# A change to a kernel

A Trainium2 kernel in raw Bass. Each change is traced through the code before it is run; then its result is given, and at the end why.

## The inputs

From the reference program:

~~~python
D_MODEL = 1024
BATCH = 1
SEQ = 512
DEPTH = 1
DEC_BATCH = 8
DEC_SEQ = 1
PAST_LEN = 1024
PAGE_SIZE = 128
D_RNN = D_MODEL
LRU_BLOCKS = 16
LRU_BW = D_RNN // LRU_BLOCKS
CONV_W = 4
LRU_C = 8.0
N_HEADS = 8
HEAD_DIM = 64
N_KV = 2
GROUP = N_HEADS // N_KV
D_Q = N_HEADS * HEAD_DIM
D_KV = N_KV * HEAD_DIM
ROPE_DIM = HEAD_DIM // 4
ROPE_THETA = 500000.0
CMP_LEN = 32
CMP_STRIDE = 16
CMP_HID = 256
SLC_BLOCK = 64
N_SEL = 16
WINDOW = 512
Q_BLOCK = 64
N_EXPERTS = 32
TOP_K = 4
D_FF = D_MODEL
SWIGLU_LIMIT = 7.0
SWIGLU_ALPHA = 1.702
EPS = 1e-6
NEG = -1e30
BIG = 1e30
kernel_name = 'hawk_nsa_moe_step'
~~~

The reference program's inputs, by name, type and shape:

~~~text
x_prompt: float32 [1, 512, 1024]
x_sample: float32 [8, 1, 1024]
page_table: int32 [8, 8]
cache_k_cmp: float32 [1, 80, 128, 2, 64]
cache_v_cmp: float32 [1, 80, 128, 2, 64]
cache_k_slc: float32 [1, 80, 128, 2, 64]
cache_v_slc: float32 [1, 80, 128, 2, 64]
cache_k_win: float32 [1, 8, 512, 2, 64]
cache_v_win: float32 [1, 8, 512, 2, 64]
state_h: float32 [1, 8, 1024]
state_conv: float32 [1, 8, 3, 1024]
g_mix: float32 [1, 1024]
w_in: float32 [1, 1024, 5400]
conv_w: float32 [1, 4, 1024]
conv_b: float32 [1, 1024]
lru_wa: float32 [1, 16, 64, 64]
lru_ba: float32 [1, 16, 64]
lru_wx: float32 [1, 16, 64, 64]
lru_bx: float32 [1, 16, 64]
lru_lambda: float32 [1, 1024]
g_q: float32 [1, 64]
g_k_cmp: float32 [1, 64]
g_k_slc: float32 [1, 64]
g_k_win: float32 [1, 64]
cmp_pos_k: float32 [1, 32, 64]
cmp_w1_k: float32 [1, 32, 64, 256]
cmp_w2_k: float32 [1, 256, 64]
cmp_pos_v: float32 [1, 32, 64]
cmp_w1_v: float32 [1, 32, 64, 256]
cmp_w2_v: float32 [1, 256, 64]
w_proj_a: float32 [1, 1024, 1024]
w_proj_b: float32 [1, 512, 1024]
w_out: float32 [1, 1024, 1024]
g_ffn: float32 [1, 1024]
router_w: float32 [1, 1024, 32]
router_b: float32 [1, 32]
exp_w_up: float32 [1, 32, 1024, 2048]
exp_b_up: float32 [1, 32, 2048]
exp_w_down: float32 [1, 32, 1024, 1024]
exp_b_down: float32 [1, 32, 1024]
~~~

## The kernel

This version passes the check below. Parts that the changes do not touch are left out, as marked.

~~~python
from contextlib import ExitStack
import math
import numpy as np
import concourse.bass as bass
from concourse import mybir
ALU = mybir.AluOpType
ACT = mybir.ActivationFunctionType
AX = mybir.AxisListType.X
F32 = mybir.dt.float32
I32 = mybir.dt.int32
U32 = mybir.dt.uint32
F32R = mybir.dt.float32r
P = 128
D = 1024
KD = D // P
NPR = 512
NSA = 8
NT = NPR + NSA
HN = NT // 2
QT_N = NPR // P
TT = QT_N + 1
PAST = 1024
PAGE = 128
NPG = PAST // PAGE
NPAGES = NSA * NPG
HD = 64
NKV = 2
NG = 4
NH = NKV * NG
NROW = NSA * NH
NHN = NH + 3 * NKV
QC = NH * HD
KVC = 6 * NKV * HD
TC = QC + KVC + 3 * NH
LP = 8
NCH = 32
CHS = PAST // 16
CF = 256
WIN = 512
NE = 32
TOPK = 4
RT = 5
RN = NT // RT
SLOTS = 5 * P
TRASH = NT
SCALE = HD ** -0.5
NEG = -1e30
EPS = 1e-6
LIMIT = 7.0
ALPHA = 1.702
SLOT = 4096
NSLOT = 6
ROUTER_IN = 80
VC = 3 * NKV * HD
class Steps:
    def __init__(self, eng, own):
        self.eng, self.own, self.n, self.last = eng, own, {}, None
    def __call__(self, ins, sem=None):
        sem = self.own if sem is None else sem
        self.n[id(sem)] = self.n.get(id(sem), 0) + 1
        ins.then_inc(sem, 1)
        self.last = (sem, self.n[id(sem)])
    def settle(self):
        self.eng.wait_ge(*self.last)
def ring_plan():
    return [("ar0", 1), ("ag0", 1), ("ar1", 1), ("ag1", 1),
            ("xsk", 2), ("w1k", 1), ("xsv", 2), ("w1v", 1),
            ("kslc", 2), ("vslc", 2), ("kwin", 1), ("vwin", 1),
            ("ga0", 1), ("gb0", 1), ("pa0", 1), ("pb0", 1),
            ("ga1", 1), ("gb1", 1), ("pa1", 1), ("pb1", 1),
            ("wo0", 1), ("wo1", 1)]
def build(nc, d):
    ctx = ExitStack()
    with ctx:
        def sb(name, shape, dt=F32):
            return ctx.enter_context(nc.sbuf_tensor(name, shape, dt))
        def sem(name):
            return ctx.enter_context(nc.semaphore(name))
        def both(name, cols):
            with nc.sbuf_tensor(name, [P, cols], F32) as plain:
                pass
            return plain, ctx.enter_context(nc.sbuf_tensor(name + "_rounded", [P, cols], F32R))
        ring, ring_r = both("ring", NSLOT * SLOT)
        slab, slab_r = both("slab", KD * TC)
# ... lines 85 to 93 left out
        ident = sb("ident", [P, P])
        SMALL = 1670
        small = sb("small", [P, SMALL])
        bank = ctx.enter_context(nc.psum_tensor("bank", [P, 8, 512], F32))
        at = [0]
        def part(n):
            at[0] += n
            assert at[0] <= SMALL
            return small[:, at[0] - n:at[0]]
# ... lines 103 to 129 left out
        ovf = part(2)
# ... lines 131 to 142 left out
        NFRONT = j
        eslot = [(NFRONT + c) % NSLOT for c in range(6)]
        ebase = [16 * loads[s] for s in eslot]
        def chunk(name, n=1):
            s = slot_of[name]
            return ring[:, s * SLOT:(s + n) * SLOT]
        def w8(name):
            return chunk(name).rearrange("p (k n) -> p k n", k=KD)
# ... lines 151 to 153 left out
        A = slab[:, 0:4 * NT].rearrange("p (m t) -> p m t", m=4)
        V = slab[:, 4 * NT:8 * NT].rearrange("p (m t) -> p m t", m=4)
        IX = slab[:, 8 * NT:12 * NT].rearrange("p (m t) -> p m t", m=4)
        Y = slab[:, 12 * NT:20 * NT].rearrange("p (m t) -> p m t", m=KD)
# ... lines 158 to 163 left out
        PR = slab[:, 0:2048].rearrange("p (b h k) -> p b h k", b=2, h=2)
        PT = slab[:, 2048:4096].rearrange("p (b h k) -> p b h k", b=2, h=2)
# ... lines 166 to 180 left out
        OA = [x.rearrange("p (g v e) -> p g v e", g=NG, v=NKV) for x in (qf[:, 576:1088], slab[:, 5120:5632])]
# ... lines 182 to 185 left out
        mb = slab[:, 5200:5200 + NT]
        sq_rows = oT_st[:, 0:D]
        xm = slab[:, 5120:5120 + 3 * D].rearrange("p (b n) -> p b n", b=3)
        tn = slab[:, 8288:8288 + 2048].rearrange("p (b n) -> p b n", b=2)
        kvf = kvraw[:, :, :].rearrange("p t c -> p (t c)")
        tT = kvf[:, 0:KD * P].rearrange("p (k t) -> p k t", k=KD)
        xr = kvf[:, 1024:1024 + 2048].rearrange("p (b n) -> p b n", b=2)
        lg = kvf[:, 3072:3072 + RT * NE].rearrange("p (t e) -> p t e", t=RT)
        oh = kvf[:, 3232:3232 + 4 * NE].rearrange("p (k e) -> p k e", k=4)
        gd = kvf[:, 3360:3360 + NE]
        gdT = kvf[:, 3392:3392 + P]
        rj = kvf[:, 3520:3520 + 128]
        gffn = qf[:, 0:D]
        bdn = qf[0:NE, D:2 * D]
        rw = oT_st[:, 0:0]
        qtf = qT[:, :, :].rearrange("p g t -> p (g t)")
        rwt = qtf[:, 0:KD * NE].rearrange("p (k e) -> p k e", k=KD)
        rcon = qtf[:, 256:256 + 4 * NE + 128 + 8]
        rbias, iota_e, slot_e, tri = rcon[:, 0:32], rcon[:, 32:64], rcon[:, 64:96], rcon[:, 96:96 + RN]
        tokid = rcon[:, 200:200 + RT].bitcast(I32)
        m4 = qtf[:, 520:520 + RT * NE].rearrange("p (t e) -> p t e", t=RT)
        mx8 = qtf[:, 680:680 + RT * 8].rearrange("p (t k) -> p t k", t=RT)
        ix8 = qtf[:, 720:720 + RT * 8].rearrange("p (t k) -> p t k", t=RT)
        ixf = qtf[:, 760:760 + RT * 4].rearrange("p (t k) -> p t k", t=RT)
        gate = qtf[:, 780:780 + RT * 4].rearrange("p (t k) -> p t k", t=RT)
        rs = qtf[:, 800:832]
        posn = qtf[:, 832:832 + RT * NE].rearrange("p (t e) -> p t e", t=RT)
        dst = qtf[:, 992:992 + RT * 4].rearrange("p (t k) -> p t k", t=RT)
        dsti = qtf[:, 1012:1012 + RT * 4].rearrange("p (t k) -> p t k", t=RT)
        pairs = qtf[:, 1032:1032 + RT * 8].rearrange("p (t k x) -> p t k x", t=RT, k=4)
        ohall = xn[:, 0:2, :].rearrange("p k t -> p (k t)")[:, 0:RT * 4 * NE]\
            .rearrange("p (t k e) -> p t k e", t=RT, k=4)
        bup = oT_st[:, D:D + 512].rearrange("p (e c) -> p e c", e=NE)
        GX = [slab[:, b * D:(b + 1) * D] for b in (0, 1)]
        XT = [slab[:, (2 + b) * D:(3 + b) * D].rearrange("p (k t) -> p k t", k=KD) for b in (0, 1)]
        HH, HL = [slab_r[:, (4 + b) * D:(5 + b) * D].rearrange("p (k t) -> p k t", k=KD) for b in (0, 1)]
        HHf = slab_r[:, 4 * D:5 * D].bitcast(F32)
        YR = [slab[:, (6 + b) * D:(7 + b) * D] for b in (0, 1)]
        AA = [slab[:, 8192 + b * 512:8704 + b * 512] for b in (0, 1)]
        UU = [slab[:, 9216 + b * 512:9728 + b * 512] for b in (0, 1)]
        SG = [wide[:, SLOT + b * 512:SLOT + (b + 1) * 512] for b in (0, 1)]
        bu2 = [wide[:, SLOT + 1024 + b * 16:SLOT + 1040 + b * 16] for b in (0, 1)]
        WH = [xn_r[:, 0:SLOT], wide_r[:, 0:SLOT]]
        WHf = [w.bitcast(F32) for w in WH]
        trow = nc.dram_tensor("token_rows", (NT + P, D), F32).ap()
        table = nc.dram_tensor("slot_table", (NE * SLOTS, 2), I32).ap()
        S = {n: sem(n) for n in """
# ... lines 233 to 240 left out
            ga_done pa_done gb_done pb_done sg_ready m_ready
            wo_done router_in xm_ready ss2 rstd2 t_ready t_turned t_copied lg_done ex_in ex_done gd_ready gd_turned
            gd_copied bd_done y0_ready m4_ready pos_done ent_ready table_in scattered bup_in ovf_ready
            xg_in ent_in x_turned xt_ready ring_used up_read sig_ready h_ready hh_ready hl_ready wh_ready wl_ready y_scaled y_added
            outs_done cache_out""".split()}
        x_rows_in, t_out = ([sem(f"{n}{b}") for b in (0, 1)] for n in ("x_rows_in", "t_out"))
        y0_out = [sem(f"y0_out{b}") for b in range(3)]
        x_in, wtok_in = ([sem(f"{n}{c}") for c in range(4)] for n in ("x_in", "wtok_in"))
        ring_in = [sem(f"ring_in{i}") for i in range(NSLOT)]
# ... lines 250 to 260 left out
        def halves(pair, n=HN):
            return bank[:, 2 * pair:2 * pair + 2, 0:n]
        def expert_slot(c):
            return ring[:, eslot[c] * SLOT:(eslot[c] + 1) * SLOT]
        def expert_slot_low(c):
            return ring_r[:, eslot[c] * SLOT:(eslot[c] + 1) * SLOT]
        def split(x):
            return x.rearrange("p (h t) -> p h t", h=2)
        def fraction(k):
            return P if k < QT_N else NSA
# ... lines 271 to 277 left out
        before = {}
# ... lines 279 to 285 left out
        def some_pages(eng, dst, pool, signal, first, n):
            with eng.Fori(first // 4, (first + n) // 4) as i:
                rows = [eng.value_load(pagetab[0:1, bass.ds(4 * i + u, 1)].bitcast(I32), min_val=0, max_val=d["n_phys"] - 1)
                        for u in range(4)]
                for u, page in enumerate(rows):
                    eng.dma_start(dst[:, bass.ds((4 * i + u) * P, P)], pool[bass.ds(page * P, P), :]).then_inc(signal, 16)
        @block.sync
        def _(sp):
# ... lines 294 to 297 left out
            def slots_free(name):
                for other in dict.fromkeys(before[name]):
                    sp.wait_ge(*frees[other])
            def load(name, src):
                slots_free(name)
                sp.dma_start(chunk(name)[:, 0:src.shape[1]], src).then_inc(ring_in[slot_of[name]], 16)
            def load_pages(name, pool, signal, pages=NPAGES):
                slots_free(name)
                some_pages(sp, chunk(name, 2), pool, signal, 0, pages)
# ... lines 307 to 336 left out
            def expert_chunk(e, c):
                dst = ring[:, eslot[c] * SLOT:(eslot[c] + 1) * SLOT]
                if c < 4:
                    q = order[c]
                    src = d["w_up"][bass.ds(e * D, D), q * 512:(q + 1) * 512].rearrange("(k p) n -> p k n", p=P)
                    dst = dst.rearrange("p (k n) -> p k n", k=KD)
                else:
                    src = d["w_down"][bass.ds(e * D + (c - 4) * 512, 512), :].rearrange("(f p) n -> p f n", p=P)
                    dst = dst.rearrange("p (f n) -> p f n", f=4)
                sp.dma_start(dst, src).then_inc(ring_in[eslot[c]], 16)
# ... lines 347 to 349 left out
            with sp.Fori(1, NE) as e:
                for c in range(6):
                    sp.wait_ge(S["ring_used"], 6 * e + c - 5)
                    expert_chunk(e, c)
            sp.wait_ge(S["ovf_ready"], 1)
            most = sp.value_load(ovf[0:1, 1:2].bitcast(I32), min_val=0, max_val=NT)
            with sp.If(most > P):
# ... lines 357 to 362 left out
        def _(pe):
            mm = pe.matmul
            def two_halves(pair, lhsT, rhs, first, last):
                for h in (0, 1):
                    r = mm(bank[:, 2 * pair + h, 0:HN], lhsT, rhs[:, h * HN:(h + 1) * HN], start=first, stop=last)
                return r
# ... lines 369 to 452 left out
            def hidden_prompt(v):
                w1 = chunk(("w1k", "w1v")[v]).rearrange("p (x l f) -> p x l f", x=2, l=LP)
                pe.wait_ge(S["xp_ready"], v + 1)
                for f in range(2):
                    if v or f:
                        pe.wait_ge(S["ghp_raw"], 2 * v + f)
                    for x in range(2):
                        for l in range(LP):
                            r = mm(bank[:, 6, 66 * x:66 * x + 66], w1[:, x, l, f * P:(f + 1) * P], xp[:, v, l, :],
                                   start=l == 0, stop=l == LP - 1)
                    r.then_inc(S["cp_done"], 1)
# ... lines 464 to 559 left out
            R = slice(0, NROW)
# ... lines 561 to 624 left out
            for m in range(KD):
                c = slice((m % 4) * P, (m % 4 + 1) * P)
                for x, (name, done, ks) in enumerate((("ga", "ga_done", KD), ("pa", "pa_done", KD),
# ... lines 628 to 645 left out
                    if m == 0 and x == 0:
                        pe.wait_ge(S["smp_dve"], 7)
                        pe.transpose(bank[0:HD, 7, 0:NROW], oS[R, :], ident[R, R]).then_inc(S["smp_pe"], 1)
            def out_rows(t):
                if t >= 2:
                    pe.wait_ge(S["xm_ready"], t - 1)
                for h in range(2):
                    w = w8(f"wo{h}")
                    if t == 0:
                        pe.wait_ge(ring_in[slot_of[f"wo{h}"]], count_of[f"wo{h}"])
                    for k in range(KD):
                        r = mm(bank[0:RN, 6 * (t % 2) + h, :], mT[:, k, t * RN:(t + 1) * RN], w[:, k, :],
                               start=k == 0, stop=k == KD - 1)
                r.then_inc(S["wo_done"], 1)
            def places(t):
                pe.wait_ge(S["m4_ready"], t + 1)
                if t == RT - 1:
                    pe.wait_ge(S["ent_ready"], t)
                for u in range(t + 1):
                    lhs = tri if u == t else onesm[:, 0:RN]
                    r = mm(bank[0:RN, 5, P:P + NE], lhs[0:RN, :], m4[0:RN, u, :], start=u == 0, stop=u == t)
                if t == RT - 1:
                    for u in range(RT):
                        r = mm(bank[0:RN, 5, P + NE:P + 2 * NE], onesm[0:RN, 0:RN], m4[0:RN, u, :],
                               start=u == 0, stop=u == RT - 1)
                r.then_inc(S["pos_done"], 1)
            def turn_tile(t):
                pe.wait_ge(S["t_ready"], t + 1)
                if t >= 2:
                    pe.wait_ge(S["y0_ready"], t - 1)
                for k in range(KD):
                    r = pe.transpose(bank[:, 2 + k // 4, (k % 4) * P:(k % 4) * P + RN], tn[0:RN, t % 2, k * P:(k + 1) * P],
                                     ident[0:RN, 0:RN])
                r.then_inc(S["t_turned"], 1)
            def logits(t):
                pe.wait_ge(S["t_copied"], t + 1)
                if t >= 1:
                    pe.wait_ge(S["m4_ready"], t)
                for k in range(KD):
                    r = mm(bank[0:RN, 4, t * NE:(t + 1) * NE], tT[:, k, 0:RN], rwt[:, k, :], start=k == 0, stop=k == KD - 1)
                r.then_inc(S["lg_done"], 1)
            def turn_gates(t):
                pe.wait_ge(S["gd_ready"], t + 1)
                pe.wait_ge(S["ent_ready"], t + 1)
                if t == RT - 1:
                    pe.wait_ge(S["ovf_ready"], 1)
                pe.transpose(bank[0:NE, 5, 0:RN], gd[0:RN, :], ident[0:RN, 0:RN]).then_inc(S["gd_turned"], 1)
            def down_biases(t):
                pe.wait_ge(S["gd_copied"], t + 1)
                if t == RT - 1:
                    pe.wait_ge(S["y0_ready"], t)
                for h in range(2):
                    r = mm(bank[0:RN, 2 + h, :], gdT[0:NE, 0:RN], bdn[:, h * 512:(h + 1) * 512], start=True, stop=True)
                r.then_inc(S["bd_done"], 1)
            pe.wait_ge(S["m_ready"], KD)
            for t in range(RT + 2):
                if t < RT:
                    out_rows(t)
                if t == 1:
                    pe.wait_ge(S["router_in"], ROUTER_IN)
                if t >= 2:
                    places(t - 2)
                if 1 <= t <= RT:
                    turn_tile(t - 1)
                if 2 <= t < RT:
                    turn_gates(t - 2)
                if 1 <= t <= RT:
                    logits(t - 1)
                if t >= RT:
                    turn_gates(t - 2)
                if t >= 2:
                    down_biases(t - 2)
            def turn_rows(n, par):
                pe.wait_ge(S["xg_in"], 16 * n + 16)
                pe.wait_ge(S["xt_ready"], n + 1)
                for k in range(KD):
                    r = pe.transpose(bank[:, 6 + k // 4, (k % 4) * P:(k % 4 + 1) * P], GX[par][:, k * P:(k + 1) * P], ident[:, :])
                r.then_inc(S["x_turned"], 1)
            def block_of(n, par, following):
                for c in range(4):
                    pe.wait_ge(ring_in[eslot[c]], 16 * n + 16 + ebase[c])
                    if c == 0:
                        pe.wait_ge(S["xt_ready"], n + 2)
                    pe.wait_ge(S["up_read"], 4 * n + c + 1)
                    w = ring[:, eslot[c] * SLOT:(eslot[c] + 1) * SLOT].rearrange("p (k n) -> p k n", k=KD)
                    for f in range(4):
                        for k in range(KD):
                            r = mm(bank[:, c, f * P:(f + 1) * P], w[:, k, f * P:(f + 1) * P], XT[par][:, k, :],
                                   start=k == 0, stop=k == KD - 1)
                    r.then_inc(S["ring_used"], 1)
                for c in (4, 5):
                    pe.wait_ge(S["wl_ready"], 2 * n + c - 3)
                    pe.wait_ge(S["hl_ready"], 2 * n + c - 3)
                    if c == 4:
                        pe.wait_ge(S["y_scaled"], n + 1)
                    elif following:
                        turn_rows(n + 1, 1 - par)
                    wl = expert_slot_low(c).rearrange("p (f n) -> p f n", f=4)
                    wh = WH[c - 4].rearrange("p (f n) -> p f n", f=4)
                    for f in range(4):
                        k = 4 * (c - 4) + f
                        for h in range(2):
                            cols = slice(h * 512, (h + 1) * 512)
                            for x, (a, w) in enumerate(((HH, wh), (HH, wl), (HL, wh))):
                                r = mm(bank[:, 4 + h, :], a[:, k, :], w[:, f, cols],
                                       start=k == 0 and x == 0, stop=k == KD - 1 and x == 2)
                    r.then_inc(S["ring_used"], 1)
# ... lines 753 to 759 left out
            block_of(NE - 1, 1, False)
            pe.wait_ge(S["ovf_ready"], 1)
            most = pe.value_load(ovf[0:1, 1:2].bitcast(I32), min_val=0, max_val=NT)
            with pe.If(most > P):
                with pe.Fori(0, NE) as e:
# ... lines 765 to 768 left out
        def _(act):
# ... lines 770 to 780 left out
            def turned_queries(t):
                act.wait_ge(S["qk_turned"], t + 1)
                m = fraction(t)
                fn(qT[:, :, t * P:t * P + m], bank[:, 6, 0:NG * m].rearrange("p (g n) -> p g n", g=NG), ACT.Copy)\
                    .then_inc(S["qk_act"], 1)
            for t in range(TT):
# ... lines 787 to 790 left out
                fn(kvraw[0:m, t, 0:512], bank[0:m, b + 1, :], ACT.Copy)
                fn(kvraw[0:m, t, 512:792], bank[0:m, b + 2, 0:280], ACT.Copy).then_inc(S["tok_copied"], 1)
                act.wait_ge(S["ss_ready"], t + 1)
                fn(rsq[0:m, t, :], ssq[0:m, t, :], ACT.Sqrt, scale=1.0 / HD, bias=eps1[0:m, 0:1]).then_inc(S["rs_root"], 1)
                if t >= 1:
                    turned_queries(t - 1)
            def gates_of(m):
                j = m % 4
                act.wait_ge(S["r_done"], m + 1)
                if m >= 4:
                    act.wait_ge(S["y_ready"], j + 1)
                fn(split(A[:, j, :]), halves(2), ACT.Tanh, scale=0.5, bias=hb[:, 0, m:m + 1]).then_inc(S["th_ready"], 1)
                act.wait_ge(S["i_done"], m + 1)
                fn(split(IX[:, j, :]), halves(3), ACT.Tanh, scale=0.5, bias=hb[:, 1, m:m + 1]).then_inc(S["ti_ready"], 1)
# ... lines 805 to 818 left out
            for m in range(KD):
# ... lines 820 to 823 left out
                fn(xpp[:, m % 2, 3 + HN:3 + NPR], bank[:, 1, 0:NPR - HN], ACT.Copy)
                fn(xps[:, m, :, 3], bank[:, 1, NPR - HN:HN], ACT.Copy).then_inc(S["ar_copied"], 1)
                if m == 0:
                    turned_queries(TT - 1)
# ... lines 828 to 835 left out
            def part_copies(v):
                for u in range(4 * v, 4 * v + 4):
                    act.wait_ge(S["cs_done"], u + 1)
                    if u >= 2:
                        act.wait_ge(S["gh_raw"], u - 1)
                    else:
                        act.wait_ge(S["y_ready"], KD)
                    fn(p1c[:, u % 2, :], bank[:, 2 * (u % 3) + 1, :], ACT.Copy).then_inc(S["p1_copied"], 1)
            def prompt_parts(v):
                for f in range(2):
                    act.wait_ge(S["cp_done"], 2 * v + f + 1)
                    act.wait_ge(S["gh_raw"], 4 * v + 4)
                    if v or f:
                        act.wait_ge(S["ghp_raw"], 2 * v + f)
                    fn(p1c[:, 0, 0:66], bank[:, 6, 66:132], ACT.Copy).then_inc(S["pp_copied"], 1)
            def gelus(v):
                act.wait_ge(S["ghp_raw"], 2 * v + 2)
                for f in range(2):
                    bias = cbias[:, 2 * v + f:2 * v + f + 1]
                    fn(ghp[:, v, f, :], ghp[:, v, f, :], ACT.Gelu_apprx_tanh, bias=bias)
                    x = gh[:, v, f, :, :]
                    fn(x, x, ACT.Gelu_apprx_tanh, bias=bias).then_inc(S["gh_gelu"], 1)
# ... lines 858 to 884 left out
            def turned(i):
                kind, qt, b, g = items[i]
                act.wait_ge(S["att_pa"], i + 1)
                if kind == "out":
                    fn(oT[:, :, qt * P:(qt + 1) * P], bank[:, 4, :].rearrange("p (g t) -> p g t", g=NG), ACT.Copy)\
                        .then_inc(S["att_ta"], 1)
                    return
                if i >= 2:
                    act.wait_ge(S["att_pv"], n_v[i - 2])
                if kind == "cmp":
                    fn(PT[:, i % 2, 0, 0:256], bank[:, 4, 0:256], ACT.Copy).then_inc(S["att_ta"], 1)
                else:
                    n = (qt + 1) * P
                    fn(PT[:, i % 2, :, 0:n], bank[:, 4:6, 0:n], ACT.Copy).then_inc(S["att_ta"], 1)
            act.wait_ge(S["ck_done"], 2)
            fn(ckT[:, :], bank[:, 0, :], ACT.Copy)
            fn(cv[:, :, :], bank[:, 2, :].rearrange("p (t c) -> p t c", t=4), ACT.Copy).then_inc(S["ck_act"], 1)
            act.wait_ge(S["ck_copied"], 2 * NG)
            exponentials(0)
            R = slice(0, NROW)
# ... lines 905 to 917 left out
                else:
                    src, out = bank[R, 5, 1:WIN], sw[R, 1:WIN]
                fn(out, src, ACT.Exp, scale=SCALE, bias=stat[R, 8:9], accum_out=stat[R, 9:10]).then_inc(S["smp_act"], 1)
            for m in range(KD):
                for x, done in ((0, "ga_done"), (1, "gb_done")):
                    act.wait_ge(S[done], m + 1)
                    if m >= 1:
                        act.wait_ge(S["m_ready"], m)
                    fn(split(sg[:, x, :]), halves(2 * x), ACT.Tanh, scale=0.5).then_inc(S["sg_ready"], 1)
            for t in range(RT + 2):
                if 1 <= t <= RT:
                    act.wait_ge(S["t_turned"], t)
                    if t >= 2:
                        act.wait_ge(S["lg_done"], t - 1)
                    fn(tT[:, :, 0:RN], bank[:, 2:4, :].rearrange("p b (k t) -> p (b k) t", k=4)[:, :, 0:RN], ACT.Copy)\
                        .then_inc(S["t_copied"], 1)
                if t >= 2:
                    act.wait_ge(S["gd_turned"], t - 1)
                    if t >= 3:
                        act.wait_ge(S["bd_done"], t - 2)
                    fn(gdT[0:NE, 0:RN], bank[0:NE, 5, 0:RN], ACT.Copy).then_inc(S["gd_copied"], 1)
                if t < RT:
                    act.wait_ge(S["xm_ready"], t + 1)
                    fn(sq_rows[0:RN, :], xm[0:RN, t % 3, :], ACT.Square, accum_out=stat[0:RN, 0:1]).then_inc(S["ss2"], 1)
                    act.wait_ge(S["ss2"], t + 1)
                    fn(stat[0:RN, 1:2], stat[0:RN, 0:1], ACT.Sqrt, scale=1.0 / D, bias=eps1[0:RN, 0:1]).then_inc(S["rstd2"], 1)
                if 1 <= t <= RT:
                    act.wait_ge(S["ex_in"], t)
                    x = ixf[0:RN, t - 1, :]
                    fn(x, x, ACT.Exp, bias=stat[0:RN, 2:3], accum_out=stat[0:RN, 3:4]).then_inc(S["ex_done"], 1)
            act.sem_inc(S["xt_ready"], 1)
            act.sem_inc(S["y_scaled"], 1)
            def turned_rows(n, par):
                act.wait_ge(S["x_turned"], n + 1)
                fn(XT[par][:, :, :], bank[:, 6:8, :].rearrange("p b (k t) -> p (b k) t", k=4), ACT.Copy)\
                    .then_inc(S["xt_ready"], 1)
            def block_of(n, par, following):
                for hf in range(2):
                    act.wait_ge(S["up_read"], 4 * n + 2 * hf + 5)
                    fn(SG[hf], AA[hf], ACT.Sigmoid, scale=ALPHA).then_inc(S["sig_ready"], 1)
                    if hf == 0:
                        act.wait_ge(ring_in[eslot[4]], 16 * n + 16 + ebase[4])
                        fn(WH[0], expert_slot(4), ACT.Copy).then_inc(S["wh_ready"], 1)
                    act.wait_ge(S["h_ready"], 2 * n + hf + 1)
                    fn(HH[:, 4 * hf:4 * hf + 4, :].rearrange("p f t -> p (f t)"), UU[hf], ACT.Copy)\
                        .then_inc(S["hh_ready"], 1)
                    if hf == 0:
                        act.wait_ge(ring_in[eslot[5]], 16 * n + 16 + ebase[5])
                        fn(WH[1], expert_slot(5), ACT.Copy).then_inc(S["wh_ready"], 1)
                if following:
                    turned_rows(n + 1, 1 - par)
                act.wait_ge(S["ring_used"], 6 * n + 6)
                fn(YR[par].rearrange("p (b n) -> p b n", b=2), bank[:, 4:6, :], ACT.Copy, scale=entf[par][:, 1:2])\
                    .then_inc(S["y_scaled"], 1)
            turned_rows(0, 0)
# ... lines 973 to 976 left out
            block_of(NE - 1, 1, False)
            act.wait_ge(S["ovf_ready"], 1)
            most = act.value_load(ovf[0:1, 1:2].bitcast(I32), min_val=0, max_val=NT)
            with act.If(most > P):
                with act.Fori(0, NE) as e:
# ... lines 982 to 985 left out
        def _(dve):
            v = nc.vector
            mine = Steps(dve, S["dve_steps"])
            def one(ins, sem=None):
                mine(ins, sem)
                mine.settle()
            one(v.memset(eps1[:, :], EPS))
            dve.wait_ge(S["small_in"], 16)
            one(v.tensor_scalar(lt[:, 0, :], lruv[:, :, 7], -1.0, None, ALU.mult))
            one(v.tensor_tensor(lt[:, 0, :], lt[:, 0, :], lruv[:, :, 7], ALU.max))
            v.tensor_scalar(negc[:, :, :], cmask[:, :, :], 1.0, -NEG, ALU.subtract, ALU.mult).then_inc(S["lam_ready"], 1)
            dve.wait_ge(S["x_root"], 1)
# ... lines 998 to 1019 left out
            def turned_keys(t):
                dve.wait_ge(S["qk_turned"], t + 1)
                m = fraction(t)
                v.tensor_copy(kT[:, :, t * P:t * P + m], bank[:, 7, 0:3 * m].rearrange("p (b n) -> p b n", b=3))\
                    .then_inc(S["qk_dve"], 1)
# ... lines 1025 to 1066 left out
            def gated_input(m):
                dve.wait_ge(S["ti_ready"], m + 1)
                x = IX[:, m % 4, :]
                one(v.scalar_tensor_tensor(x, x, 1.0, xc[:, m % 2, :], ALU.add, ALU.mult))
# ... lines 1071 to 1102 left out
            def prompt_rows(vv):
                src = kT[:, 0, 0:NPR] if vv == 0 else bank[:, 7, :]
                src = src.rearrange("p (c l two) -> p two l c", c=NCH, l=LP)
                for kv in range(2):
                    for l2 in range(2):
                        mine(v.tensor_copy(xp[l2 * HD:(l2 + 1) * HD, vv, :, kv * NCH:(kv + 1) * NCH],
                                           src[kv * HD:(kv + 1) * HD, l2, :, :]))
                one(v.tensor_copy(xp[:, vv, :, 64:66], posc[:, vv, :, :]), S["xp_ready"])
# ... lines 1111 to 1211 left out
            def sample_queries():
                one(v.memset(qbd[:, :], 0.0))
                one(v.memset(qz[:, :], 0.0))
                for kv in range(NKV):
                    r0 = slice(kv * HD, (kv + 1) * HD)
                    one(v.tensor_copy(qbd[r0, :].rearrange("p (n g v) -> p v g n", n=NSA, g=NG)[:, kv, :, :], qT[r0, :, NPR:NT]))
                for n in range(NSA):
                    one(v.tensor_copy(qz[:, n * (NROW + NH):n * (NROW + NH) + NH], qbd[:, n * NH:(n + 1) * NH]),
                        S["smp_dve"] if n == NSA - 1 else None)
# ... lines 1221 to 1232 left out
            R = slice(0, NROW)
            def sel(x, m, w):
                return x.rearrange("p (a o) -> p a o", o=1).to_broadcast([NROW, m, w])
# ... lines 1236 to 1272 left out
            def branch_turned(b, tiles):
                dve.wait_ge(S["smp_act"], 3 - b)
                w, wn = stat[R, 17 + b:18 + b], stat[R, 19 + b:20 + b]
                one(v.tensor_tensor(w, stat[R, 9:10], stat[R, 12:13], ALU.add))
                one(v.reciprocal(w, w))
                one(v.tensor_tensor(w, w, stat[R, 1 + b:2 + b], ALU.mult))
                one(v.tensor_tensor(wn, w, stat[R, 12:13], ALU.mult))
                dve.wait_ge(S["smp_pe"], 8 - 2 * b)
                one(v.tensor_copy(pt[:, 0:tiles * NROW], bank[:, 6, 0:tiles * NROW]), S["smp_dve"])
            def branch_out(b):
                dve.wait_ge(S["smp_pe"], 9 - 2 * b)
                x = sw2[R, :].rearrange("p (a e) -> p a e", e=HD)
                one(v.tensor_tensor(x.rearrange("p (b a) e -> p b a e", b=2), bank[R, 2 - 2 * b:4 - 2 * b, :].rearrange("p b (a e) -> p b a e", e=HD),
                                    sel16[R, :].rearrange("p (b a o) -> p b a o", b=2, o=1).to_broadcast([NROW, 2, 8, HD]), ALU.mult))
                one(v.tensor_reduce(sw2o[R, :], sw2[R, :].rearrange("p (a e) -> p e a", e=HD), AX, ALU.add))
                one(v.scalar_tensor_tensor(oS[R, :], vn[:, b, :], stat[R, 19 + b:20 + b], oS[R, :], ALU.mult, ALU.add))
                one(v.scalar_tensor_tensor(oS[R, :], sw2o[R, :], stat[R, 17 + b:18 + b], oS[R, :], ALU.mult, ALU.add), S["smp_dve"])
# ... lines 1290 to 1326 left out
            N = slice(0, RN)
            def residual(t):
                dve.wait_ge(S["wo_done"], t + 1)
                dve.wait_ge(x_rows_in[t % 2], 16 * (t // 2 + 1))
                if t >= 3:
                    dve.wait_ge(y0_out[t % 3], 16)
                b = 6 * (t % 2)
                one(v.scalar_tensor_tensor(xm[N, t % 3, :].rearrange("p (h n) -> p h n", h=2), bank[N, b:b + 2, :], 0.5,
                                           xr[N, t % 2, :].rearrange("p (h n) -> p h n", h=2), ALU.mult, ALU.add), S["xm_ready"])
            def normalise(t):
                dve.wait_ge(S["rstd2"], t + 1)
                one(v.reciprocal(stat[N, 4:5], stat[N, 1:2]))
                if t >= 2:
                    dve.wait_ge(t_out[t % 2], 16 * (t // 2))
                    dve.wait_ge(S["t_turned"], t - 1)
                if t == 0:
                    dve.wait_ge(S["router_in"], ROUTER_IN)
                one(v.scalar_tensor_tensor(tn[N, t % 2, :], xm[N, t % 3, :], stat[N, 4:5], gffn[N, :], ALU.mult, ALU.mult),
                    S["t_ready"])
            def choose(t):
                dve.wait_ge(S["lg_done"], t + 1)
                one(v.tensor_tensor(lg[N, t, :], bank[N, 4, t * NE:(t + 1) * NE], rbias[N, :], ALU.add))
                one(v.max(mx8[N, t, :], lg[N, t, :]))
                mine(v.tensor_scalar(stat[N, 2:3], mx8[N, t, 0:1], -1.0, None, ALU.mult))
                one(v.tensor_copy(ixf[N, t, :], mx8[N, t, 0:4]), S["ex_in"])
                one(v.max_index(ix8[N, t, :].bitcast(U32), mx8[N, t, :], lg[N, t, :]))
                one(v.tensor_copy(rs[N, 0:4], ix8[N, t, 0:4].bitcast(U32)))
                for k in range(TOPK):
                    mine(v.tensor_scalar(ohall[N, t, k, :], iota_e[N, :], rs[N, k:k + 1], None, ALU.is_equal))
                mine.settle()
                one(v.tensor_reduce(m4[N, t, :], ohall[N, t, :, :].rearrange("p k e -> p e k"), AX, ALU.add), S["m4_ready"])
                dve.wait_ge(S["ex_done"], t + 1)
                one(v.reciprocal(stat[N, 5:6], stat[N, 3:4]))
                one(v.tensor_scalar(gate[N, t, :], ixf[N, t, :], stat[N, 5:6], None, ALU.mult))
                if t >= 1:
                    dve.wait_ge(S["gd_turned"], t)
                one(v.tensor_scalar(gd[N, :], ohall[N, t, 0, :], gate[N, t, 0:1], None, ALU.mult))
                for k in range(1, TOPK):
                    one(v.scalar_tensor_tensor(gd[N, :], ohall[N, t, k, :], gate[N, t, k:k + 1], gd[N, :], ALU.mult, ALU.add),
                        S["gd_ready"] if k == TOPK - 1 else None)
            def places(t):
                dve.wait_ge(S["pos_done"], t + 1)
                one(v.tensor_tensor(posn[N, t, :], bank[N, 5, P:P + NE], slot_e[N, :], ALU.add))
                x = ohall[N, t, :, :]
                one(v.tensor_tensor(x, x, posn[N, t, :].rearrange("p (o e) -> p o e", o=1).to_broadcast([RN, 4, NE]), ALU.mult))
                mine(v.tensor_copy(pairs[N, t, :, 0].bitcast(I32), tokid[N, t:t + 1].to_broadcast([RN, 4])))
                mine(v.tensor_copy(pairs[N, t, :, 1], gate[N, t, :]))
                one(v.tensor_reduce(dst[N, t, :], x, AX, ALU.add))
                one(v.tensor_copy(dsti[N, t, :].bitcast(I32), dst[N, t, :]), S["ent_ready"])
            def first_rows(t):
                dve.wait_ge(S["bd_done"], t + 1)
                x = xm[N, t % 3, :].rearrange("p (h n) -> p h n", h=2)
                one(v.tensor_tensor(x, x, bank[N, 2:4, :], ALU.add), S["y0_ready"])
            for t in range(RT + 2):
                if t < RT:
                    residual(t)
                if t >= 2:
                    places(t - 2)
                if t == RT + 1:
                    one(v.tensor_reduce(ovf[N, 0:1], bank[N, 5, P + NE:P + 2 * NE], AX, ALU.max))
                    one(v.tensor_copy(ovf[N, 1:2].bitcast(I32), ovf[N, 0:1]), S["ovf_ready"])
                if t < RT:
                    normalise(t)
                if 1 <= t <= RT:
                    choose(t - 1)
                if t >= 2:
                    first_rows(t - 2)
            dve.wait_ge(S["bup_in"], 16)
            dve.sem_inc(S["up_read"], 4)
            def block_of(n, e, par):
                one_bias = bu2[par]
                v.tensor_copy(one_bias, bup[:, bass.ds(e, 1), :].rearrange("p o c -> p (o c)")).then_inc(S["bias_ready"], 1)
                dve.wait_ge(S["bias_ready"], n + 1)
                for hf in range(2):
                    dve.wait_ge(S["ring_used"], 6 * n + 2 * hf + 1)
                    for f in range(4):
                        c = 4 * hf + f
                        r = v.tensor_scalar(AA[hf][:, f * P:(f + 1) * P], bank[:, 2 * hf, f * P:(f + 1) * P],
                                            one_bias[:, c:c + 1], LIMIT, ALU.add, ALU.min)
                    r.then_inc(S["up_read"], 1)
                    dve.wait_ge(S["ring_used"], 6 * n + 2 * hf + 2)
                    for f in range(4):
                        c = KD + 4 * hf + f
                        r = v.tensor_scalar(UU[hf][:, f * P:(f + 1) * P], bank[:, 2 * hf + 1, f * P:(f + 1) * P],
                                            one_bias[:, c:c + 1], LIMIT, ALU.add, ALU.min)
                    r.then_inc(S["up_read"], 1)
                    dve.wait_ge(S["up_read"], 4 * n + 2 * hf + 6)
                    v.tensor_scalar(UU[hf], UU[hf], -LIMIT, 1.0, ALU.max, ALU.add).then_inc(S["u_ready"], 1)
                    dve.wait_ge(S["u_ready"], 2 * n + hf + 1)
                    v.tensor_tensor(UU[hf], UU[hf], AA[hf], ALU.mult).then_inc(S["ua_ready"], 1)
                    dve.wait_ge(S["ua_ready"], 2 * n + hf + 1)
                    dve.wait_ge(S["sig_ready"], 2 * n + hf + 1)
                    v.tensor_tensor(UU[hf], UU[hf], SG[hf], ALU.mult).then_inc(S["h_ready"], 1)
                    dve.wait_ge(S["hh_ready"], 2 * n + hf + 1)
                    half = slice(4 * hf, 4 * hf + 4)
                    v.tensor_tensor(HL[:, half, :].rearrange("p f t -> p (f t)"), UU[hf],
                                    HHf[:, hf * 512:(hf + 1) * 512], ALU.subtract).then_inc(S["hl_ready"], 1)
                    if hf == 0:
                        for c in (4, 5):
                            dve.wait_ge(S["wh_ready"], 2 * n + c - 3)
                            v.tensor_tensor(expert_slot_low(c), expert_slot(c), WHf[c - 4], ALU.subtract).then_inc(S["wl_ready"], 1)
            with dve.Fori(0, NE // 2) as pair:
                block_of(2 * pair, 2 * pair, 0)
                block_of(2 * pair + 1, 2 * pair + 1, 1)
            dve.wait_ge(S["ovf_ready"], 1)
            most = dve.value_load(ovf[0:1, 1:2].bitcast(I32), min_val=0, max_val=NT)
            with dve.If(most > P):
                with dve.Fori(0, NE) as e:
# ... lines 1435 to 1437 left out
        def _(pool):
            dma = pool.dma_start
            dma(ident[:, :], d["ident"]).then_inc(S["ident_in"], 16)
            dma(pagetab[0:1, :].bitcast(I32), d["pages"]).then_inc(S["page_in"], 16)
            dma(gain.rearrange("p h c -> p (h c)"), d["gains"]).then_inc(S["gains_in"], 16)
            pool.wait_ge(S["qk_ready"], TT)
# ... lines 1444 to 1471 left out
            dma(tokid, d["tokid"]).then_inc(S["router_in"], 16)
            def first_rows_out(t):
                pool.wait_ge(S["y0_ready"], t + 1)
                dma(d["y"][t * RN:(t + 1) * RN, :], xm[0:RN, t % 3, :]).then_inc(y0_out[t % 3], 16)
            pool.wait_ge(S["kv_out"], 16 * (TT + 1))
            for t in range(2):
                dma(xr[0:RN, t, :], d["x_rows"][t * RN:(t + 1) * RN, :]).then_inc(x_rows_in[t], 16)
            pool.wait_ge(S["m_ready"], KD)
            dma(bup.rearrange("p e c -> p (e c)"), d["b_up"]).then_inc(S["bup_in"], 16)
            pool.wait_ge(S["table_in"], 48)
            for t in range(RT + 2):
                if t < RT:
                    pool.wait_ge(S["t_ready"], t + 1)
                    dma(trow[t * RN:(t + 1) * RN, :], tn[0:RN, t % 2, :]).then_inc(t_out[t % 2], 16)
                if t + 2 < RT:
                    dma(xr[0:RN, t % 2, :], d["x_rows"][(t + 2) * RN:(t + 3) * RN, :]).then_inc(x_rows_in[t % 2], 16)
                if t >= 2:
                    pool.wait_ge(S["ent_ready"], t - 1)
                    for k in range(TOPK):
                        pool.indirect_dma_start(out=table, out_offset=bass.IndirectOffsetOnAxis(ap=dsti[0:RN, t - 2, k:k + 1].bitcast(U32), axis=0),
                                                in_=pairs[0:RN, t - 2, k, :].bitcast(I32), in_offset=None)\
                            .then_inc(S["scattered"], 16)
                    if t < RT + 1:
                        first_rows_out(t - 2)
            pool.wait_ge(S["scattered"], 16 * RT * TOPK)
            for b in (0, 1):
                pool.wait_ge(t_out[b], 16 * ((RT + 1 - b) // 2))
            def gather(n, par, row):
                dma(ent[par][:, :], table[bass.ds(row, P), :]).then_inc(S["ent_in"], 16)
                pool.wait_ge(S["ent_in"], 16 * n + 16)
                pool.sem_inc(S["pool_steps"], 1)
                pool.indirect_dma_start(out=GX[par][:, :], out_offset=None, in_=trow[:, :],
                                        in_offset=bass.IndirectOffsetOnAxis(ap=ent[par][:, 0:1].bitcast(U32), axis=0))\
                    .then_inc(S["xg_in"], 16)
            def add_rows(n, par):
                pool.wait_ge(S["y_scaled"], n + 2)
                pool.sem_inc(S["pool_steps"], 1)
                pool.indirect_dma_start(out=d["y"][:, :], out_offset=bass.IndirectOffsetOnAxis(ap=ent[par][:, 0:1].bitcast(U32), axis=0),
                                        in_=YR[par], in_offset=None, compute_op=ALU.add).then_inc(S["y_added"], 16)
                pool.wait_ge(S["y_added"], 16 * n + 16)
            gather(0, 0, 0)
            first_rows_out(RT - 1)
            for b in range(3):
                pool.wait_ge(y0_out[b], 16 * ((RT + 2 - b) // 3))
            gather(1, 1, SLOTS)
            with pool.Fori(0, NE // 2 - 1) as pair:
                for b in range(2):
                    add_rows(2 * pair + b, b)
                    gather(2 * pair + (b + 2), b, (2 * pair + (b + 2)) * SLOTS)
            add_rows(NE - 2, 0)
            add_rows(NE - 1, 1)
            pool.wait_ge(S["ovf_ready"], 1)
            most = pool.value_load(ovf[0:1, 1:2].bitcast(I32), min_val=0, max_val=NT)
            with pool.If(most > P):
                with pool.Fori(0, NE) as e:
# ... lines 1527 to 1530 left out
def _constants():
# ... lines 1532 to 1534 left out
    c["causal"] = np.where(k <= q, 0.0, NEG).astype(f)
    c["ident"] = np.eye(P, dtype=f)
    cm = np.zeros((P, QT_N, 32), f)
    for t in range(QT_N):
# ... lines 1539 to 1559 left out
    c["iota16"] = np.tile(np.arange(16, dtype=f), (P, 1))
    n, ch = np.arange(512) // CHS, np.arange(512) % CHS
    c["smask"] = np.where((n[None, :] == rn[:, None]) & (ch < CHS - 1)[None, :], 0.0, NEG).astype(f)
    c["rcon"] = np.concatenate([np.tile(np.arange(NE, dtype=f), (P, 1)), np.tile(np.arange(NE, dtype=f) * SLOTS, (P, 1)),
# ... lines 1564 to 1568 left out
def _layouts(x):
# ... lines 1570 to 1588 left out
    def cols(a):
        k = a.shape[0] // P
        return a.reshape(k, P, 2, 512).transpose(2, 1, 0, 3).reshape(2, P, k * 512)
# ... lines 1592 to 1609 left out
    gains = np.concatenate([np.tile(x["g_q"][0], NH)] + [np.tile(x[n][0], NKV) for n in ("g_k_cmp", "g_k_slc", "g_k_win")])
# ... lines 1611 to 1643 left out
_OUTPUTS = {"y": (NT + P, D), "o_kv": (NT, KVC), "o_kwin": (P, NSA, WIN), "o_vwin": (NSA, WIN, P),
            "o_h": (P, KD, 9), "o_pconv": (P, KD, 3), "o_sconv": (P, KD, NSA, 4)}
def kernel(**inputs):
# ... lines 1647 to 1650 left out
    d = {n: nc.dram_tensor("in_" + n, a.shape, mybir.dt.from_np(a.dtype), kind="ExternalInput").ap() for n, a in arrays.items()}
    d |= {n: nc.dram_tensor("out_" + n, s, F32, kind="ExternalOutput").ap() for n, s in _OUTPUTS.items()}
# ... lines 1653 to 1670 left out
~~~

## The check

Each version is built for the chip and then run in the instruction-level simulator with its race detector on. The run must end, and the outputs must be finite and agree with the reference within bounds. A version can fail by a data race, a semaphore race, a deadlock, NaN or inf, wrong values, a read of memory that it has not written, or a refusal by the build. The simulator fills memory that was never written with NaN and refuses most reads of bytes that still belong to an earlier tile.

## Change 1, to the kernel above

~~~diff
--- before.py
+++ after.py
@@ -192,9 +192,8 @@
         xr = kvf[:, 1024:1024 + 2048].rearrange("p (b n) -> p b n", b=2)
         lg = kvf[:, 3072:3072 + RT * NE].rearrange("p (t e) -> p t e", t=RT)
         oh = kvf[:, 3232:3232 + 4 * NE].rearrange("p (k e) -> p k e", k=4)
-        gd = kvf[:, 3360:3360 + NE]
+        gd = [kvf[:, 3360:3360 + NE], kvf[:, 3520:3520 + NE]]
         gdT = kvf[:, 3392:3392 + P]
-        rj = kvf[:, 3520:3520 + 128]
         gffn = qf[:, 0:D]
         bdn = qf[0:NE, D:2 * D]
         rw = oT_st[:, 0:0]
@@ -687,9 +686,9 @@
             def turn_gates(t):
                 pe.wait_ge(S["gd_ready"], t + 1)
                 pe.wait_ge(S["ent_ready"], t + 1)
-                if t == RT - 1:
+                if t >= RT - 2:
                     pe.wait_ge(S["ovf_ready"], 1)
-                pe.transpose(bank[0:NE, 5, 0:RN], gd[0:RN, :], ident[0:RN, 0:RN]).then_inc(S["gd_turned"], 1)
+                pe.transpose(bank[0:NE, 5, 0:RN], gd[t % 2][0:RN, :], ident[0:RN, 0:RN]).then_inc(S["gd_turned"], 1)
             def down_biases(t):
                 pe.wait_ge(S["gd_copied"], t + 1)
                 if t == RT - 1:
@@ -703,7 +702,7 @@
                     out_rows(t)
                 if t == 1:
                     pe.wait_ge(S["router_in"], ROUTER_IN)
-                if t >= 2:
+                if 2 <= t <= RT:
                     places(t - 2)
                 if 1 <= t <= RT:
                     turn_tile(t - 1)
@@ -711,6 +710,8 @@
                     turn_gates(t - 2)
                 if 1 <= t <= RT:
                     logits(t - 1)
+                if t == RT:
+                    places(RT - 1)
                 if t >= RT:
                     turn_gates(t - 2)
                 if t >= 2:
@@ -924,6 +925,11 @@
                     if m >= 1:
                         act.wait_ge(S["m_ready"], m)
                     fn(split(sg[:, x, :]), halves(2 * x), ACT.Tanh, scale=0.5).then_inc(S["sg_ready"], 1)
+            def turned_gates(t):
+                act.wait_ge(S["gd_turned"], t + 1)
+                if t >= 1:
+                    act.wait_ge(S["bd_done"], t)
+                fn(gdT[0:NE, 0:RN], bank[0:NE, 5, 0:RN], ACT.Copy).then_inc(S["gd_copied"], 1)
             for t in range(RT + 2):
                 if 1 <= t <= RT:
                     act.wait_ge(S["t_turned"], t)
@@ -931,11 +937,8 @@
                         act.wait_ge(S["lg_done"], t - 1)
                     fn(tT[:, :, 0:RN], bank[:, 2:4, :].rearrange("p b (k t) -> p (b k) t", k=4)[:, :, 0:RN], ACT.Copy)\
                         .then_inc(S["t_copied"], 1)
-                if t >= 2:
-                    act.wait_ge(S["gd_turned"], t - 1)
-                    if t >= 3:
-                        act.wait_ge(S["bd_done"], t - 2)
-                    fn(gdT[0:NE, 0:RN], bank[0:NE, 5, 0:RN], ACT.Copy).then_inc(S["gd_copied"], 1)
+                if 2 <= t < RT:
+                    turned_gates(t - 2)
                 if t < RT:
                     act.wait_ge(S["xm_ready"], t + 1)
                     fn(sq_rows[0:RN, :], xm[0:RN, t % 3, :], ACT.Square, accum_out=stat[0:RN, 0:1]).then_inc(S["ss2"], 1)
@@ -945,6 +948,8 @@
                     act.wait_ge(S["ex_in"], t)
                     x = ixf[0:RN, t - 1, :]
                     fn(x, x, ACT.Exp, bias=stat[0:RN, 2:3], accum_out=stat[0:RN, 3:4]).then_inc(S["ex_done"], 1)
+                if t >= RT:
+                    turned_gates(t - 2)
             act.sem_inc(S["xt_ready"], 1)
             act.sem_inc(S["y_scaled"], 1)
             def turned_rows(n, par):
@@ -1358,11 +1363,12 @@
                 dve.wait_ge(S["ex_done"], t + 1)
                 one(v.reciprocal(stat[N, 5:6], stat[N, 3:4]))
                 one(v.tensor_scalar(gate[N, t, :], ixf[N, t, :], stat[N, 5:6], None, ALU.mult))
-                if t >= 1:
-                    dve.wait_ge(S["gd_turned"], t)
-                one(v.tensor_scalar(gd[N, :], ohall[N, t, 0, :], gate[N, t, 0:1], None, ALU.mult))
+                if t >= 2:
+                    dve.wait_ge(S["gd_turned"], t - 1)
+                g = gd[t % 2][N, :]
+                one(v.tensor_scalar(g, ohall[N, t, 0, :], gate[N, t, 0:1], None, ALU.mult))
                 for k in range(1, TOPK):
-                    one(v.scalar_tensor_tensor(gd[N, :], ohall[N, t, k, :], gate[N, t, k:k + 1], gd[N, :], ALU.mult, ALU.add),
+                    one(v.scalar_tensor_tensor(g, ohall[N, t, k, :], gate[N, t, k:k + 1], g, ALU.mult, ALU.add),
                         S["gd_ready"] if k == TOPK - 1 else None)
             def places(t):
                 dve.wait_ge(S["pos_done"], t + 1)
@@ -1380,15 +1386,16 @@
             for t in range(RT + 2):
                 if t < RT:
                     residual(t)
-                if t >= 2:
+                if 2 <= t <= RT:
                     places(t - 2)
-                if t == RT + 1:
-                    one(v.tensor_reduce(ovf[N, 0:1], bank[N, 5, P + NE:P + 2 * NE], AX, ALU.max))
-                    one(v.tensor_copy(ovf[N, 1:2].bitcast(I32), ovf[N, 0:1]), S["ovf_ready"])
                 if t < RT:
                     normalise(t)
                 if 1 <= t <= RT:
                     choose(t - 1)
+                if t == RT:
+                    places(RT - 1)
+                    one(v.tensor_reduce(ovf[N, 0:1], bank[N, 5, P + NE:P + 2 * NE], AX, ALU.max))
+                    one(v.tensor_copy(ovf[N, 1:2].bitcast(I32), ovf[N, 0:1]), S["ovf_ready"])
                 if t >= 2:
                     first_rows(t - 2)
             dve.wait_ge(S["bup_in"], 16)
@@ -1491,7 +1498,7 @@
                         pool.indirect_dma_start(out=table, out_offset=bass.IndirectOffsetOnAxis(ap=dsti[0:RN, t - 2, k:k + 1].bitcast(U32), axis=0),
                                                 in_=pairs[0:RN, t - 2, k, :].bitcast(I32), in_offset=None)\
                             .then_inc(S["scattered"], 16)
-                    if t < RT + 1:
+                    if t < RT:
                         first_rows_out(t - 2)
             pool.wait_ge(S["scattered"], 16 * RT * TOPK)
             for b in (0, 1):
@@ -1510,6 +1517,7 @@
                                         in_=YR[par], in_offset=None, compute_op=ALU.add).then_inc(S["y_added"], 16)
                 pool.wait_ge(S["y_added"], 16 * n + 16)
             gather(0, 0, 0)
+            first_rows_out(RT - 2)
             first_rows_out(RT - 1)
             for b in range(3):
                 pool.wait_ge(y0_out[b], 16 * ((RT + 2 - b) // 3))
~~~

### Trace

**Step 1. The hunks, in order.**
- H1: `gd` becomes two [P,32] views, `kvf[:, 3360:3392]` and `kvf[:, 3520:3552]`; the name `rj` goes.
- H2: PE `turn_gates` waits on `ovf_ready` for t = 3 and 4 and reads `gd[t % 2]`; bank 5.
- H3, H4: PE calls `places(4)` at t = 5, after `logits(4)`, instead of at t = 6; bank 5, columns 128:192.
- H5 to H7: ACT gets `turned_gates`; trips 2 to 4 keep its place, trips 5 and 6 move it behind the Exp.
- H8: DVE `choose` writes `gd[t % 2]` and waits for `gd_turned` t-1 from t = 2.
- H9: DVE `places(4)` and the `ovf` reduce move to t = 5, behind `choose(4)`.
- H10, H11: Pool no longer issues `first_rows_out(3)` at t = 5; it issues it after `gather(0, 0, 0)`.

**Step 2. H1, the new bytes.** `kvraw` has at least 5·792 = 3960 columns, from the writes `kvraw[0:m, t, 512:792]` with t up to 4, so 3520:3552 lies inside. `gdT` ends at 3520, so there is no overlap with it. Are old reads of those columns finished? DVE reaches `choose` only after `residual(0)`, which waits for `x_rows_in`; Pool issues that load after `kv_out` reaches 16·(TT+1). PE's attention work precedes `wo_done`. Any use of `rj` in left-out lines is not visible, and none appears in the printed ones.

**Step 3. H8, reuse of gd.** t = 0 and t = 1 write different buffers without a wait. t = 2 waits `gd_turned` ≥ 1, so `turn_gates(0)` has read buffer 0. t = 3 waits for 2, covering buffer 1. t = 4 waits for 3, covering `turn_gates(2)`. Each write follows the read of its own buffer. The four accumulating operations go through `one`, which settles each time.

**Step 4. Is the new trip 5 a cycle?**
- PE at t = 5: `places(3)`, `turn_tile(4)`, `logits(4)`, `places(4)`, `turn_gates(3)`, `down_biases(3)`.
- DVE: `places(3)` needs `pos_done` 4; `choose(4)` needs `lg_done` 5, `ex_done` 5 and `gd_turned` 3; then `places(4)`, `ovf`, `first_rows(3)`.
- ACT: copy of tile 4 to `tT`, then Exp on `ex_in` 5, then `turned_gates(3)`.

`turn_tile(4)` needs `t_ready` 5, which DVE's `normalise(4)` gave at t = 4, and `y0_ready` 3, from `first_rows(2)` at t = 4. `logits(4)` needs `t_copied` 5, before any gate wait on ACT. `places(4)` needs `m4_ready` 5, given midway through `choose(4)`, and `ent_ready` 4, given by `places(3)`. `turn_gates(3)` needs `ovf_ready`, after `choose(4)`, whose Exp ACT has already run because `turned_gates(3)` sits behind it. The chain ends. At t = 6, `turn_gates(4)`, `turned_gates(4)` with `bd_done` 4, `down_biases(4)` with `y0_ready` 4, and `first_rows(4)` follow one another.

**Step 5. Bank 5 under the new order.** Can `places(4)` write while ACT reads columns 0:104 of bank 5? The last ACT read, for gate tile 2, is finished: `down_biases(2)` waited `gd_copied` 3 on PE at t = 4. DVE's read by `places(3)` is covered by `ent_ready` 4. `turn_gates(3)` then writes bank 5 while DVE might be reading 128:192; `if t >= RT - 2:` makes it wait for `ovf_ready`, after both DVE reads. `turn_gates(4)` comes after `gd_copied` 4. Bank 5 is clean.

**Step 6. Banks 2 and 3, and gdT.** `down_biases(3)` overwrites tile 4's transpose, which ACT has copied, since `logits(4)` waited `t_copied` 5. `down_biases(4)` waits `y0_ready` 4. `gdT` is rewritten only after `bd_done`, by `act.wait_ge(S["bd_done"], t)`. These hold.

**Step 7. H10, counts.** `first_rows_out(0)`, `(1)`, `(2)` go out at Pool t = 2, 3, 4. `residual(3)` waits `y0_out[0]` 16 and `residual(4)` waits `y0_out[1]` 16; both arrive. The final waits ask 32, 32, 16; tiles 0 and 3, 1 and 4, and 2 supply them. The sums agree.

**Step 8. H11, the bytes of the moved read.** `first_rows_out(3)` reads `xm[0:RN, 0, :]`, which is slab columns 5120:6144, rows 0:104. `HL` is `slab_r[:, 5 * D:6 * D]`, also 5120:6144, over the same storage as `slab`. DVE writes `HL` in `block_of(0, …)`. Is that write behind the completion of the DMA?

Walking back from the first `HL` write: `hh_ready` 1, `h_ready` 1, `sig_ready` 1, `ring_used` 1 and 2, then PE's first block. PE waits `xt_ready` 2: one from ACT's `act.sem_inc(S["xt_ready"], 1)` and one from `turned_rows(0, 0)`. That needs `x_turned` 1, and `turn_rows` needs `xg_in` 16, the end of `gather(0, 0, 0)`. The DMA now comes after that gather: `gather(0, 0, 0)`, then `first_rows_out(RT - 2)`. The only waits for `y0_out[0]` 32 stand behind it on Pool, before `gather(1, 1, SLOTS)`.

Does DVE depend on `gather(1)` before its first `HL` write? `turn_rows(1)` occurs in PE's c == 5 arm, after `hl_ready` 1 and 2. ACT takes `turned_rows(1)` after both halves. So no: both halves of `HL` for block 0 are written before anything needs `gather(1)`.

**Step 9. What the old place gave.** Formerly the DMA of tile 3 was issued at t = 5, ahead of the scatters of tile 4 and of both gather DMAs on the same Pool queue. The Trainium skill's DMA page states that within one queue of one SDMA engine, a later descriptor's completion guarantees that an earlier one has finished reading. The read of `xm[0]` was thereby ahead of later completions that Pool waited on. With the DMA behind the gather, `xg_in` 16 says nothing of it, so that ordering is lost.

**Step 10. Is tile 4 in the same trouble?** `first_rows_out(4)` reads `xm[1]`, 6144:7168, which is `YR[0]`. ACT writes `YR[0]` after `turned_rows(1, 1)`, hence after `xg_in` 32, and `gather(1)` is issued after the `y0_out` waits. That read is closed; only slot 0 is exposed.

**Step 11. Unseen lines.** PE's lines 753 to 759, ACT's 973 to 976 and SP's 347 to 349 are left out. No printed wait outside Pool and `residual` names `y0_out`, and `residual` asks only for 16.

**Step 12. Weighing.** Gate double-buffering, bank 5 and the waits of trips 5 and 6 hold. The fault is the DMA read of `xm[0]` by `first_rows_out(3)` against DVE's write of `HL` in expert 0, on the same bytes with nothing ordering them. It holds on every schedule as an unordered pair, whatever the timing. Wrong rows in `y` would be only a possible consequence. The forecast is a data race.

Verdict before the run: it fails with a data race (chance of passing: 10 in 100).

### Result

The version failed with a data race.

~~~text
RaceCondition: Single-core race (core 0)
WRITE(slab_rounded) without proper synchronization with prior op READ(slab) that updates y0_out0 to 32, but this WRITE only waited on y0_out0 >= 16. The prior op is SDMA packets on SWDGE queue 0 (qPoolDynamic) engines 0,1,2,3,4,5,6,7,8,9,10,11,12,13,14 (#94 on engine 0).
Prior Instruction I-8500 :  PL DMACopy wait:S[y0_ready]>=4 out=[dt.float32@out_y_set+319488:[[1024, 104], [1, 1024]]] in=[dt.float32@slab_set+5120:[[10432, 104], [1, 1024]]] queue=qPoolDynamic mode=Copy oob_is_err=True cce_op=AluOpType.bypass single_packet=False ant_dge_precooked=False  update:S[y0_out0]+=16
Current Instruction I-7815 : DVE TensorTensor wait:S[hh_ready]>=R[DVE_tmp_7807] out=[dt.float32r@slab_rounded_set+5120:[[10432, 128], [1, 512]]] in=[dt.float32@slab_set+9216:[[10432, 128], [1, 512]], dt.float32@slab_rounded_set+4096:[[10432, 128], [1, 512]]] op=AluOpType.subtract  update:S[hl_ready]++1
~~~

## Trying a fix

Step 8 of the trace found it: I-8500 is `first_rows_out(3)`, reading columns 5120:6144 and raising `y0_out0` to 32; I-7815 is DVE's first `HL` write, which inherits only the 16 from `residual(3)`. DVE needs its own wait for 32, which keeps the DMA's new place.

~~~diff
--- before.py
+++ after.py
@@ -1401,4 +1401,5 @@
             dve.wait_ge(S["bup_in"], 16)
             dve.sem_inc(S["up_read"], 4)
+            dve.wait_ge(y0_out[0], 32)
             def block_of(n, e, par):
                 one_bias = bu2[par]
~~~

Tiles 0 and 3 bring `y0_out[0]` to exactly 32, so the wait puts the whole read ahead of every `HL` write. Pool reaches that DMA with `gather(0, 0, 0)` and `y0_ready` 4, neither of which needs DVE's expert loop, so no cycle appears. `YR[0]` and `YR[1]` stay behind the waits before `gather(1, 1, SLOTS)`. What remains is a second fault hidden by the first, perhaps in the moved gate work or left-out lines; that seems unlikely. Chance of passing: 88 in 100.

The patched version passed the check.

The run confirms that a DVE wait for the full count of 32 removes the reported race; the patched version was not run on a chip. The patch cures the fault and keeps the change whole. DVE's first expert work now waits for that DMA too, though PE's four up chunks are released by the `sem_inc` before it. Issuing `first_rows_out(RT - 2)` ahead of `gather(0, 0, 0)` is another place, untested.

## Why change 1 failed

A DMA's read of its source is finished for another engine only once that engine's waits lead back to the DMA's full completion count, or to something ordered behind the read. Before the change the second kind likely held: within one ring a later packet's write comes after an earlier packet's read, and DVE waited, through other engines, on later DMAs of that queue. On a chip, overwritten `xm` rows could reach `y`, since nothing orders the pair; whether timing lets it happen was not run.

The trace in hindsight. The forecast was right, by the true cause, and step 8 decided it. Recounted, its values hold: `xt_ready` 2, `xg_in` 16, `hl_ready` 1 and 2. Steps 7 and 10 also recount correctly: final waits 32, 32, 16, and `xm[1]` on `YR[0]` at 6144. Step 11 rested on left-out lines; the message settles that no unseen wait covered this write. Step 9's account of the old order fits the passing kernel, but no message names it. The patched version passed with the rest of the change in place, so the simulator has nothing against steps 3 to 6.

To carry over. When a DMA that reads a reused buffer is moved behind another DMA on its queue, check whether the next writer was ordered only by that other DMA's completion; look for a wait on the moved DMA's own full count, or on something else that is ordered behind its read.
